# A change to a kernel

A Trainium2 kernel in raw Bass. Each change is traced through the code before it is run; then its result is given, and at the end why.

## The inputs

From the reference program:

~~~python
D_MODEL = 1024
BATCH = 1
SEQ = 512
DEPTH = 2
HEAD_DIM = 64
ROT_DIM = HEAD_DIM // 4
ROPE_THETA = 500000.0
NORM_EPS = 1e-6
Q_BLOCK = 128
NEG_INF = -1e30
FORCED = 1e9
NSA_HEADS = 4
NSA_CMP_LEN = 32
NSA_CMP_STRIDE = 16
NSA_CMP_HIDDEN = 256
NSA_SLC_LEN = 64
NSA_TOPK = 16
NSA_WINDOW = 512
NSA_W = NSA_HEADS * HEAD_DIM
S5_GROUPS = 16
S5_GROUP_CH = 16
S5_W = S5_GROUPS * S5_GROUP_CH
S5_STATE = 64
GDN_HEADS = 4
GDN_CONV = 4
GDN_CHUNK = 64
GDN_W = GDN_HEADS * HEAD_DIM
SB_HEADS = 4
SB_W = SB_HEADS * HEAD_DIM
N_BRANCH = 4
BRANCH_W = NSA_W
D_FF = 256 * math.ceil(8 * D_MODEL / (3 * 256))
IN_SPLITS = (NSA_W, 6 * HEAD_DIM, 3 * NSA_HEADS, S5_W, 3 * GDN_W, GDN_HEADS, GDN_HEADS, GDN_W, 3 * SB_W, N_BRANCH * D_MODEL)
D_IN = sum(IN_SPLITS)
IN_OFFSETS = tuple(int(v) for v in np.cumsum(IN_SPLITS)[:-1])
kernel_name = "hybrid_nsa_s5_gdn_stickbreaking_block"
~~~

The reference program's inputs, by name, type and shape:

~~~text
x: float32 [1, 512, 1024]
positions: int32 [1, 512]
attn_norm: float32 [2, 1024]
w_in: float32 [2, 1024, 6804]
nsa_q_norm: float32 [2, 64]
nsa_k_norm: float32 [2, 3, 64]
nsa_cmp_pos: float32 [2, 2, 32, 64]
nsa_cmp_k_w1: float32 [2, 2048, 256]
nsa_cmp_k_w2: float32 [2, 256, 64]
nsa_cmp_v_w1: float32 [2, 2048, 256]
nsa_cmp_v_w2: float32 [2, 256, 64]
s5_lam_re: float32 [2, 16, 64]
s5_lam_im: float32 [2, 16, 64]
s5_log_dt: float32 [2, 16]
s5_b_re: float32 [2, 16, 64, 16]
s5_b_im: float32 [2, 16, 64, 16]
s5_c_re: float32 [2, 16, 16, 64]
s5_c_im: float32 [2, 16, 16, 64]
s5_d: float32 [2, 256]
s5_glu_w: float32 [2, 256, 512]
gdn_conv_w: float32 [2, 4, 768]
gdn_a_log: float32 [2, 4]
gdn_dt_bias: float32 [2, 4]
gdn_o_norm: float32 [2, 64]
w_branch: float32 [2, 4, 256, 1024]
w_out: float32 [2, 1024, 1024]
ffn_norm: float32 [2, 1024]
w_gate: float32 [2, 1024, 2816]
w_up: float32 [2, 1024, 2816]
w_down: float32 [2, 2816, 1024]
~~~

## The kernel

This version passes the check below. Parts that the changes do not touch are left out, as marked.

~~~python
from contextlib import ExitStack
import concourse.bass as bass
import numpy as np
from concourse import mybir
ALU = mybir.AluOpType
ACT = mybir.ActivationFunctionType
AX_X = mybir.AxisListType.X
F32 = mybir.dt.float32
I32 = mybir.dt.int32
BF16 = mybir.dt.bfloat16
F32R = mybir.dt.float32r
P = 128
# ... lines 13 to 16 left out
DEPTH = 2
HD = 64
FF = 2816
FT = FF // P
# ... lines 21 to 36 left out
LATER = ([(f"z{i}", [(O_Z + P * i, P)]) for i in range(2)]
# ... lines 38 to 40 left out
         + [(f"sb{i}", [(O_SB + P * i, P)]) for i in range(4)])
TILES = FIRST + LATER
KEPT = [f"gdn{i}" for i in range(6)] + ["kskw", "vsvw", "q0", "q1", "u0", "u1", "sb0", "sb1", "sb2", "sb3", "z0", "z1"]
TI = {name: i for i, name in enumerate(KEPT)}
NPJ = len(KEPT)
GATES = [f"gate{g}" for g in range(4 * KT)]
FILL = {"blocks": [1, 1, 1, 1, 1, 1, 1, 1], "hidden": 1, "gelu": 1, "gsum": 2, "qk": 1, "grow": 1,
        "turn": 0, "skq": 2, "level": [0, 0, 0, 0, 1, 0], "chunk": [1, 1, 1, 0], "oss": 1,
        "s5": [3, 2], "glu": 2, "sb": [2, 1, 1, 1, 1], "norms": 1, "rot": 2,
# ... lines 50 to 55 left out
BEFORE_NSA = GLU_AT + sum(FILL["sb"])
# ... lines 57 to 63 left out
def _slabs():
# ... lines 65 to 70 left out
    for f in range(FT):
# ... lines 72 to 77 left out
PER_LAYER = {"ab_exp": 2, "ab_ready": 3, "abc_done": 2, "args_ready": 4, "at_part": 4, "blocks_ready": 4,
             "bpad_ready": 2, "br_ps": 24, "br_taken": 32, "bt_ps": 6, "bt_taken": 6, "bu_ps": 2, "cmp1_ps": 1,
# ... lines 80 to 87 left out
             "ot_ps": 4, "p_ready": 32, "pack_loaded": 32, "pc_ready": 1, "pct_ps": 4, "pct_ready": 4,
# ... lines 89 to 107 left out
NPK = _pack_columns()
C_AT = NPK - 512
# ... lines 110 to 125 left out
ALL = NAMES * DEPTH
NALL = len(ALL)
SLABS = [{n: layer * NSLAB + i for n, i in SLAB.items()} for layer in range(DEPTH)]
# ... lines 129 to 141 left out
def program(nc, a_x, a_pos, a_const, a_pack, a_w, a_gates, a_out):
    with ExitStack() as ctx:
        sems = []
        def sem(name):
            s = ctx.enter_context(nc.semaphore(name))
            sems.append(s)
            return s
        PS = [ctx.enter_context(nc.psum_tensor(f"bank{i}", [P, 512], F32)) for i in range(8)]
        place = {}
        top = [nc.sbuf_base]
        def sb(name, shape, dt=F32, at=None, skip=0):
            size = int(np.prod(shape[1:])) * (2 if dt == BF16 else 4)
            if at is None:
                place[name] = top[0] = -(-top[0] // 32) * 32
                top[0] += size
            else:
                place[name] = place[at] + skip
# ... lines 159 to 165 stand in the diff
        gload = sb("gload", [P, 4, 4, S], at="hH")
        raw = sb("raw", [P, RING, KT, P])
        wH = sb("wH", [P, SPLIT, KT, P], F32R)
        wL = sb("wL", [P, SPLIT, KT, P], F32R)
        cosT = sb("cosT", [P, S])
        sinT = sb("sinT", [P, S])
        small = sb("small", [P, 632])
        negm16 = sb("negm16", [P, P], BF16)
        id16 = sb("id16", [P, P], BF16)
        kcv = sb("kcv", [P, 96])
        state = sb("state", [P, 2, P])
        powers = sb("powers", [P, 128])
        arena = sb("arena", [P, 12288])
        comp = sb("comp", [P, 4, S])
        bt = sb("bt", [P, 8, 2, P], at="comp")
        pj = sb("pj", [P, NPJ, S])
        sbv = sb("sbv", [P, NT, 256])
        gst = sb("gst", [P, 2, S])
        oH = sb("oH", [P, 8, S], F32R, at="arena")
        oL = sb("oL", [P, 8, S], F32R, at="arena", skip=4 * 4096)
        mH = sb("mH", [P, KT, S], F32R, at="pj")
        mLow = sb("mLow", [P, KT, S], F32R, at="pj", skip=4 * 4096)
        hidH = sb("hidH", [P, FT, S], F32R, at="arena")
        hidL = sb("hidL", [P, FT, S], F32R, at="pj")
# ... lines 190 to 206 left out
        q = {n: sem(n) for n in """
            pack_loaded slab_done proj_taken dve_step act_step
            bpad_ready bt_ps bt_taken abc_done sm_ps sm_ready trig_done
# ... lines 210 to 250 left out
        vn3 = arena[:, 4096:4480].rearrange("p (i b e) -> p i b e", i=2, b=3)
        vn = vn3[:, :, 0::2, :]
        vn_cols = arena[:, 4096:4480].rearrange("p (i c) -> p i c", i=2)
        wt = arena[:, 4608:5632].rearrange("p (t i c) -> p t i c", t=4, i=2)
        o_raw = arena[:, 0:1024].rearrange("p (i s) -> p i s", i=2)
        o_sq = arena[:, 1024:2048].rearrange("p (i s) -> p i s", i=2)
        o_rs = arena[:, 2048:3072].rearrange("p (i s) -> p i s", i=2)
        z_th = arena[:, 3072:4096].rearrange("p (i s) -> p i s", i=2)
        gdn_out = pj[:, TI["z0"]:TI["z0"] + 2, :]
        s5_out = pj[:, TI["u0"]:TI["u0"] + 2, :]
        sb_out = pj[:, TI["sb0"]:TI["sb0"] + 2, :]
        nsa_out = pj[:, TI["q0"]:TI["q0"] + 2, :]
        mixed = [nsa_out, s5_out, gdn_out, sb_out]
        MERGE = (1, 2, 3, 0)
        OUT_AT = {(1, 0): 1, (1, 1): 2, (2, 0): 4, (2, 1): 5, (3, 0): 6, (3, 1): 7, (0, 0): 0, (0, 1): 3}
        def half(h):
            return slice(HD * (h % 2), HD * (h % 2) + HD)
# ... lines 268 to 274 stand in the diff
        aT_flat = arena[:, 8192:10240]
        rs1 = arena[:, 1024:1536]
        hs = arena[:, 4096:8192].rearrange("p (k s) -> p k s", k=KT)
        sq, sq_acc = arena[:, 11264:12288].rearrange("p (a s) -> p a s", a=2), comp[:, 0, :]
        rope_sin, rope_cos, rope_r = gst[:, 0, :], gst[:, 1, :], arena[:, 2048:2560]
        def small_cols(x):
            return x.rearrange("p k c -> p (k c)")[:, 0:KT * 20]
        th = arena[:, 0:3072].rearrange("p (t s) -> p t s", t=6)
        sqk = mT_flat.rearrange("p (t s) -> p t s", t=4)
        rqk = mY_flat.rearrange("p (t s) -> p t s", t=4)
        cx, ct, cmp_flat = comp[:, 0, 0:124], comp[:, 0, 128:252], comp[:, 0, 256:380]
        cmp_h = cmp_flat.rearrange("p (c n) -> p c n", c=4)
        cmpT = comp[:, 1, :]
        kc_s, kc_r = comp[:, 0, 384:415], comp[:, 0, 416:447]
        kcT, vc = kcv[:, 0:NCMP], kcv[:, 32:96]
        cmp_w = [[x.rearrange("p (c n) -> p c n", c=4) for x in xs] for xs in (
            [arena[:, 4096 + 1024 * j:5120 + 1024 * j] for j in range(4)],
# ... lines 292 to 297 left out
        a_re, a_im = (powers[:, 24 * i:24 * i + 24].rearrange("p (m i) -> p m i", m=3) for i in range(2))
# ... lines 299 to 301 left out
        bp0 = pj[:, TI["vsvw"], :].rearrange("p (r i s) -> p r i s", r=2, i=8)
# ... lines 303 to 311 left out
        gy_out = gy.rearrange("p k (j t) -> p k j t", t=4)
        def sb_z(h, kb):
            return arena[:, 2048 * (h % 2) + S * kb:2048 * (h % 2) + S * kb + S]
        def sb_sp(h, kb):
            return arena[:, 4096 + 2048 * (h % 2) + S * kb:4096 + 2048 * (h % 2) + S * kb + S]
        def sb_e(n):
            return pj[:, n % 4, :]
        nqn, nqr, nsq, nrs = tiles(0, 3), tiles(1536, 3), tiles(3072, 3), tiles(4608, 3)
        kpad = (tiles(6144, 2), pj[:, 4:6, :])
        nts = nsq
        nP, npt = (tiles(7168, 4), pj[:, 0:4, :]), tiles(9216, 4)
        nvt = arena[:, 11264:11776].rearrange("p (t c) -> p t c", t=4)
        npc_flat = arena[:, 4608:5104]
        npc = npc_flat.rearrange("p (u n) -> p u n", u=16)
        npct = arena[:, 5120:5632]
        nO, nO2 = arena[:, 5632:5888], arena[:, 5888:6144]
        PTN = [sum(m // 2 + 1 for m in range(k)) for k in range(2 * NT + 1)]
# ... lines 329 to 335 stand in the diff
            @block.sync
            def _(sp):
                sp.dma_start(pack[:, 0:KT], a_pack[0, :, 0:KT]).then_inc(x_loaded[0], 16)
                sp.dma_start(raw[:, 0].rearrange("p k c -> p (k c)")[:, 0:KT * 20], a_w[0, :, 0:KT * 20])\
                  .then_inc(slab_loaded[0], 16)
                sp.dma_start(raw[:, 1], a_w[1].rearrange("p (k c) -> p k c", k=KT)).then_inc(slab_loaded[1], 16)
                for n in range(4):
                    sp.dma_start(xT[:, 2 * n:2 * n + 2, :], a_x[:, 2 * n:2 * n + 2, :]).then_inc(x_loaded[n], 16)
                sp.dma_start(const[:, 0:P], a_const[:, 0:P]).then_inc(x_loaded[3], 16)
                for s in range(RING):
                    sp.wait_ge(slab_taken[s], 1)
                    sp.dma_start(raw[:, s], a_w[RING + s].rearrange("p (k c) -> p k c", k=KT)).then_inc(slab_loaded[s], 16)
# ... lines 348 to 354 stand in the diff
                        sp.dma_start(raw[:, s], a_w[r * RING + s].rearrange("p (k c) -> p k c", k=KT))\
                          .then_inc(slab_loaded[s], 16)
                of = nth(DEPTH - 1)
                for dt in range(KT):
                    sp.wait_ge(*of("dn_taken", dt + 1))
                    sp.dma_start(a_out[:, dt, :], xT[:, dt, :]).then_inc(s_out, 16)
                for s in range(RING):
                    sp.wait_ge(slab_loaded[s], 16 * (NALL // RING))
            @block.tensor
            def _(pe):
                for layer in range(DEPTH):
                    of, slabs = nth(layer), SLABS[layer]
                    mm = nc.tensor.matmul
                    used = [layer * NSLAB]
                    def raw_slab(name):
                        i = slabs[name]
# ... lines 371 to 384 left out
                    def mm3(out, a, b, start, stop):
                        mm(out, a[0], b[0], start=start, stop=False)
                        mm(out, a[0], b[1], start=False, stop=False)
                        return mm(out, a[1], b[0], start=False, stop=stop)
# ... lines 389 to 433 left out
                    for k in range(KT):
# ... lines 435 to 441 left out
                        if k == (3 if layer else KT - 1):
# ... lines 443 to 445 left out
                            mm(PS[5][:, :], ones, sq_acc, start=True, stop=True).then_inc(q["ss_ps"], 1)
# ... lines 447 to 473 left out
                    for kv, blocks in enumerate((bk, bv)):
                        for j in range(4):
# ... lines 476 to 481 left out
                            for c in range(4):
                                last = mm(PS[6 + kv][32 * c:32 * c + 32, 0:256], blocks[:, 4 * j + c, :], cmp_w[kv][j][:, c, :],
# ... lines 484 to 487 left out
                    for c in range(4):
                        last = mm(PS[5][:, 31 * c:31 * c + 31], cmpT[:, P * c:P * c + P], cst("stack")[:, 0:NCMP],
                                  start=True, stop=True)
                    last.then_inc(q["cmp_nat"], 1)
                    fill(FILL["gelu"])
                    w = raw_slab("cw2")
                    pe.wait_ge(*of("cmp_hid", 1))
                    for hc in range(2):
                        mm(PS[7][:, 128:159], w[:, P * hc:P * hc + P], cmp_h[:, hc, :], start=(hc == 0), stop=(hc == 1))
                    for hc in range(2):
                        last = mm(PS[7][0:31, 192:256], cmp_h[:, 2 + hc, :], w[:, 256 + HD * hc:256 + HD * hc + HD],
                                  start=(hc == 0), stop=(hc == 1))
                    raw_used(last, "cw2")
                    pe.wait_ge(*of("head_sq", 1))
                    mm(PS[7][:, 320:351], blk, kc_s, start=True, stop=True).then_inc(q["head_ss"], 1)
                    def block_products(g):
                        for i in range(4 * g, 4 * g + 4):
# ... lines 505 to 511 stand in the diff
                        pe.wait_ge(*of("bt_taken", c + 1))
                        for i in range(2 * c, 2 * c + 2):
                            for r in range(2):
                                last = nc.tensor.transpose(PS[(7, 2)[c % 2]][:, (2 * (i % 2) + r) * P:(2 * (i % 2) + r + 1) * P],
                                                           bpad[:, r, i].rearrange("p t s -> p (t s)"), ident)
                        last.then_inc(q["bt_ps"], 1)
                    fill(FILL["gsum"])
                    pe.wait_ge(*of("ab_ready", 3))
                    mm(PS[2][:, 0:16], cst("le"), g16, start=True, stop=True)
                    mm(PS[2][:, 16:32], ones, g16, start=True, stop=True).then_inc(q["gsum_ps"], 1)
                    for i in range(4):
                        pe.wait_ge(*of("sqk_ready", i + 1))
                        if i == 3:
                            pe.wait_ge(*of("rstd_ready", 1))
                        mm(PS[3 + i][:, :], blk, mT_flat[:, S * i:S * i + S], start=True, stop=True).then_inc(q["qkss_ps"], 1)
                    fill(FILL["qk"])
                    pe.wait_ge(*of("bpad_ready", 1))
# ... lines 529 to 532 left out
                    for b in range(4):
                        pe.wait_ge(*of("qk_rstd", b + 1))
                        for j, (tt, h) in enumerate(UNITS[4 * b:4 * b + 4]):
                            last = mm(PS[3 + b][:, P * j:P * j + P], g16[:, 4 * tt + h:4 * tt + h + 1].broadcast_to([P, P]),
# ... lines 537 to 553 left out
                    for other, done in ((2, "skk_ps"), (0, "skq_ps")):
                        for b in range(4):
# ... lines 556 to 559 left out
                            for j, (tt, h) in enumerate(UNITS[4 * b:4 * b + 4]):
                                last = mm(PS[3 + b][:, P * j:P * j + P], cv[half(h), 2 + h // 2, P * tt:P * tt + P],
# ... lines 562 to 570 left out
                    def y_product(n):
# ... lines 572 to 578 left out
                        for j in range(4):
                            last = mm(PS[2 + n % 2][:, P * j:P * j + P], mL[:, 4 * b + j, :], mU[:, 4 * b + j, :],
# ... lines 581 to 589 left out
                    def u_product(n):
# ... lines 591 to 595 left out
                        for j in range(4):
                            last = mm(PS[4 + n % 2][:, P * j:P * j + P], mT[:, 4 * b + j, :], mY[:, 4 * b + j, :],
# ... lines 598 to 616 left out
                    for tt in range(NT):
                        bank = PS[2 + tt]
                        for h in range(H):
                            last = mm(bank[half(h), P * (h // 2):P * (h // 2) + P], kbg[:, tt, HD * h:HD * h + HD],
                                      mU[:, unit(tt, h), :], start=True, stop=True)
                        last.then_inc(q["wt_ps"], 1)
                    def chunk_values(tt):
                        if tt >= 2:
                            pe.wait_ge(*of("vn_ready", tt - 1))
                        for h in range(H):
                            mm(PS[2 + tt % 2][:, HD * h:HD * h + HD], mU[:, unit(tt, h), :], vb[:, tt, HD * h:HD * h + HD],
# ... lines 628 to 630 left out
                    for tt in range(NT):
                        pe.wait_ge(*of("st_ready", 4 * tt + 1))
                        for i in range(2):
                            last = mm(PS[2 + tt % 2][:, P * i:P * i + P], wt[:, tt, i, :], state[:, i, :],
# ... lines 635 to 640 left out
                        for i in range(2):
                            mm(PS[6 + tt % 2][:, P * i:P * i + P], state[:, i, :], qd[:, i, P * tt:P * tt + P],
                               start=(i == 0), stop=False, skip_group_check=True)
                        pe.wait_ge(*of("vn_ready", tt + 1))
                        for i in range(2):
                            last = mm(PS[4 + tt % 2][:, P * i:P * i + P], kdec[:, tt, P * i:P * i + P], vn[:, i, :, :],
                                      start=True, stop=True)
                        last.then_inc(q["su_ps"], 1)
                        for h in range(H):
                            c = HD * (h % 2)
                            last = mm(PS[6 + tt % 2][:, P * (h // 2):P * (h // 2) + P], vn_cols[:, h // 2, c:c + P],
# ... lines 652 to 656 left out
                    for i in range(2):
                        pe.wait_ge(*of("head_sq", 1 + i + 1))
                        mm(PS[2 + i][:, :], blk, o_sq[:, i, :], start=True, stop=True).then_inc(q["head_ss"], 1)
                    fill(FILL["oss"])
                    pe.wait_ge(*of("head_rstd", 3))
                    pe.wait_ge(*of("st_ready", 17))
                    pe.wait_ge(*of("u_chunks", NT))
                    for g in range(2):
                        for r in range(2):
                            for i in range(4):
                                last = mm(PS[2 + 2 * g + r][:, P * i:P * i + P], bt[:, 4 * g + i, r, :], uc[:, 4 * g + i, :],
                                          start=True, stop=True)
                        last.then_inc(q["bu_ps"], 1)
                    pe.wait_ge(*of("o_taken", NT))
                    for i in range(8):
                        mm(PS[6 + i // 4][:, P * (i % 4):P * (i % 4) + P], tT[:, i, :], uc[:, i, :],
                           start=(i % 4 == 0), stop=False, skip_group_check=True)
                    for g in range(2):
                        fill(FILL["s5"][g])
# ... lines 676 to 682 stand in the diff
                    fill(FILL["glu"])
                    pe.wait_ge(*of("gy_ready", 2))
                    w = raw_slab("glu").rearrange("p (k c) -> p k c", k=2)
                    for m in range(4):
                        for k in range(2):
                            last = mm(PS[4 + m][:, :], w[:, k, P * m:P * m + P], gy[:, k, :], start=(k == 0), stop=(k == 1))
                    raw_used(last, "glu")
                    def sb_scores(n):
                        h, kb = n // 4, 3 - n % 4
                        if n >= 2:
                            pe.wait_ge(*of("z_copied", n - 1))
                        i = h // 2
                        mm(PS[2 + n % 2][:, 0:S - P * kb], pjt[f"sb{2 + i}"][half(h), P * kb:P * kb + P],
                           pjt[f"sb{i}"][half(h), P * kb:S], start=True, stop=True).then_inc(q["sbz_ps"], 1)
                    def sb_sums(n):
                        h, kb = n // 4, 3 - n % 4
# ... lines 699 to 702 left out
                        for j in range(kb, NT):
                            last = mm(out[:, P * (j - kb):S - P * kb], cst("ge") if j == kb else ones,
                                      sb_sp(h, j)[:, P * j:S], start=(j == kb), stop=(j == NT - 1), skip_group_check=True)
                        last.then_inc(q["cum_ps"], 1)
                    def sb_values(h):
# ... lines 708 to 710 left out
                        for kb in range(NT):
                            last = mm(PS[6 + h % 2][half(h), P * kb:S], sbv[:, kb, HD * h:HD * h + HD],
                                      sb_z(h, kb)[:, P * kb:S], start=(kb == 0), stop=(kb == NT - 1), skip_group_check=True)
                        last.then_inc(q["sbpv_ps"], 1)
                    for h in range(H + 1):
# ... lines 716 to 723 left out
                        fill(FILL["sb"][h])
                        if h:
                            sb_values(h - 1)
                    for i in range(3):
                        pe.wait_ge(*of("head_sq", 3 + i + 1))
                        mm(PS[2 + i][:, :], blk, nsq[:, i, :], start=True, stop=True).then_inc(q["head_ss"], 1)
# ... lines 730 to 733 left out
                    for i in range(3):
                        pe.wait_ge(*of("qn_ready", i + 1))
                        mm(PS[2 + i][:, :], cst("rot"), nqn[:, i, :], start=True, stop=True).then_inc(q["rot_ps"], 1)
                    for par in range(2):
                        for tt in range(NT):
                            for i in range(2):
                                c = NCMP * (2 * tt + i)
                                last = mm(PS[6 + par][:, c:c + NCMP], nqn[HD * par:HD * par + HD, i, P * tt:P * tt + P],
# ... lines 742 to 759 left out
                    def nsa_scores(m, heads):
                        qt, br = m // 2, m % 2
                        wid = P * (qt + 1)
                        for h in heads:
# ... lines 764 to 767 left out
                            mm(out[:, 0:wid], nqr[:, h // 2, P * qt:P * qt + P], kpad[h % 2][:, br, 0:wid],
                               start=True, stop=False, skip_group_check=True)
                            mm(out[:, wid - P:wid], id16[:, :], negm16[:, :], start=False, stop=True,
# ... lines 771 to 777 left out
                    for m in range(2 * NT):
# ... lines 779 to 792 left out
                        if br == 0:
# ... lines 794 to 796 left out
                            for h in range(H):
                                last = mm(PS[6][:, 256 + HD * h:256 + HD * h + HD], npct[0:NCMP, P * h:P * h + P],
                                          vc[0:NCMP, :], start=True, stop=True)
                        pe.wait_ge(*of("pt_ready", PTN[m] + qt + 1))
                        for h in range(H):
                            for kb in range(qt + 1):
                                last = mm(PS[6 + br][:, HD * h:HD * h + HD], npt[:, kb, P * h:P * h + P],
# ... lines 804 to 837 left out
                    mm(PS[0][:, :], ones, hs2[:, KT - 1, :], start=True, stop=True).then_inc(q["ss_ps"], 1)
                    for f in range(1, FT):
# ... lines 840 to 849 left out
                    for dt in range(KT):
# ... lines 851 to 853 left out
                        elif dt == 0:
                            pe.wait_ge(*of("hid_tmp", FT - 2))
                        for j in range(3):
                            w = slab(f"dn{dt}_{j}")
                            n = min(KT, FT - KT * j)
# ... lines 859 to 866 left out
            def _(a):
                act = nc.scalar.activation
                chain, split = [0], [0]
                for layer in range(DEPTH):
                    of, slabs = nth(layer), SLABS[layer]
                    def step(ins):
                        chain[0] += 1
                        ins.then_inc(q["act_step"], 1)
                        a.wait_ge(q["act_step"], chain[0])
# ... lines 876 to 964 left out
                    for i, (name, _) in enumerate(FIRST):
# ... lines 966 to 976 left out
                        if i == 2:
# ... lines 978 to 981 left out
                            a.wait_ge(*of("pack_loaded", 32))
# ... lines 983 to 1092 left out
                    for h in range(H + 1):
# ... lines 1094 to 1115 left out
                        fill(FILL["sb"][h])
# ... lines 1117 to 1172 left out
                        high_to(ahead(slabs[f"br{dt}"]))
                    a.wait_ge(*of("merged_sum", KT))
                    act(mH[:, KT - 1, :], mtmp[:, (KT - 1) % 2, 0, :], ACT.Copy).then_inc(q["merged_high"], 1)
                    nxt = nth(layer + 1)
                    for k in range(KT):
                        high_to(ahead(slabs[f"out{k}"]))
                        a.wait_ge(*of("xo_ready", k + 1))
                        act(hH[:, k, :], xT[:, k, :], ACT.Copy, scale=prm("fn")[:, k:k + 1]).then_inc(q["h_high"], 1)
                        act(hs2[:, k, :], xT[:, k, :], ACT.Square).then_inc(q["sq_ready"], 1)
                    high_to(ahead(slabs["fg0"]))
                    a.wait_ge(*of("ss_ps", 2))
                    rsqrt(rs2, PS[0][:, :], D, q["rstd_ready"])
                    for f in range(FT):
                        a.wait_ge(*of("ga_ready", 2 * f + 1))
                        act(ft[:, f % 2, :], fa[:, f % 2, :], ACT.Tanh, scale=0.5).then_inc(q["fg_tanh"], 1)
                        high_to(ahead(slabs[f"fg{f}"]))
# ... lines 1189 to 1204 stand in the diff
                        high_to(ahead(slabs[f"dn{dt}_2"]))
            @block.vector
            def _(v):
                chain = [0]
                for layer in range(DEPTH):
                    of, slabs = nth(layer), SLABS[layer]
                    tt_, ts, stt = nc.vector.tensor_tensor, nc.vector.tensor_scalar, nc.vector.scalar_tensor_tensor
                    M, A_, SU = ALU.mult, ALU.add, ALU.subtract
                    def step(ins):
                        chain[0] += 1
                        ins.then_inc(q["dve_step"], 1)
                        v.wait_ge(q["dve_step"], chain[0])
                    split = [layer * NSLAB + POOL_END]
                    def low_to(end):
                        while split[0] < min(end, (layer + 1) * NSLAB):
                            i = split[0]
                            split[0] += 1
                            v.wait_ge(q["w_high"], ORD[i] + 1)
                            tt_(wL[:, ORD[i] % SPLIT], raw[:, i % RING], wH[:, ORD[i] % SPLIT].bitcast(F32), SU)\
                                .then_inc(slab_taken[i % RING], 1)
                    def low(out, x, high):
                        return tt_(out, x, high.bitcast(F32), SU)
                    def late_low(k, of):
                        v.wait_ge(*of("h_high", k + 1))
                        stt(hL[:, k, :], xT[:, k, :], prm("an")[:, k:k + 1], hH[:, k, :].bitcast(F32), M, SU)\
# ... lines 1230 to 1269 left out
                    v.wait_ge(*of("pack_loaded", 32))
# ... lines 1271 to 1274 left out
                    if layer == 0:
                        v.wait_ge(s_const, 32)
                        step(v.tensor_copy(rope_cos, cosT[:, :].bitcast(I32)))
                        step(ts(rope_sin, rope_cos, cst("freq"), None, M))
                        step(ts(rope_r, rope_sin, INV_2PI, ROUND, M, A_))
                        step(ts(rope_cos, rope_r, ROUND, None, SU))
                        for c in (C1, C2, C3):
                            step(stt(rope_sin, rope_cos, -c, rope_sin, M, A_))
                        step(ts(rope_sin, rope_sin, -3.1415925, 3.1415925, ALU.max, ALU.min))
                        step(stt(rope_cos, rope_sin, -1.0, rope_sin, M, ALU.max))
                        step(ts(negm16[:, :], cst("lt"), NEG, None, M))
                        step(v.tensor_copy(id16[:, :], ident))
                    v.memset(state[:, :, :], 0.0).then_inc(q["st_ready"], 1)
                    lre, lim = prm("lre"), prm("lim")
                    v.wait_ge(*of("trig_done", 1))
                    step(tt_(theta, lim, dt5, M))
                    step(tt_(lrdt, lre, dt5, M))
                    step(ts(tmp1, theta, INV_2PI, ROUND, M, A_))
                    step(ts(tmp1, tmp1, ROUND, None, SU))
                    step(stt(thr, tmp1, -C1, theta, M, A_))
                    step(stt(thr, tmp1, -C2, thr, M, A_))
                    step(stt(thr, tmp1, -C3, thr, M, A_))
                    step(ts(thr, thr, -3.1415925, 3.1415925, ALU.max, ALU.min))
                    stt(thabs, thr, -1.0, thr, M, ALU.max).then_inc(q["abc_done"], 1)
                    step(ts(uh, thr, INV_2PI, ROUND12, M, A_))
                    step(ts(uh, uh, ROUND12, None, SU))
                    step(stt(ul, uh, -C1, thr, M, A_))
# ... lines 1302 to 1308 stand in the diff
                    step(tt_(tmp1, lim, lim, M))
                    step(tt_(den, den, tmp1, A_))
                    step(v.reciprocal(den, den))
                    v.wait_ge(*of("trig_done", 4))
                    ar, ai = a_re[:, 0, :], a_im[:, 0, :]
                    tt_(mag4, mag, mag, M)
                    tt_(ar, mag, cosa, M)
                    step(tt_(ai, mag, sina, M))
                    tt_(mag4, mag4, mag4, M)
                    step(ts(abr, ar, 1.0, None, SU))
                    tt_(tmp1, abr, lre, M)
                    step(tt_(tmp2, ai, lim, M))
                    step(tt_(fre, tmp1, tmp2, A_))
                    tt_(f_re[:, 4, :], fre, den, M)
                    tt_(tmp1, ai, lre, M)
                    step(tt_(tmp2, abr, lim, M))
                    step(tt_(fim, tmp1, tmp2, SU))
                    step(tt_(f_im[:, 4, :], fim, den, M))
                    def times_a(*pairs):
# ... lines 1328 to 1333 left out
                        for n, (_, _, re, im) in enumerate(pairs):
                            tt_(re, pow_tmp[:, 4 * n], pow_tmp[:, 4 * n + 1], SU)
                            last = tt_(im, pow_tmp[:, 4 * n + 2], pow_tmp[:, 4 * n + 3], A_)
                        step(last)
                    for n in range(4):
                        pairs = [(f_re[:, 4 - n, :], f_im[:, 4 - n, :], f_re[:, 3 - n, :], f_im[:, 3 - n, :])]
                        if n < 2:
                            pairs.append((a_re[:, n, :], a_im[:, n, :], a_re[:, n + 1, :], a_im[:, n + 1, :]))
                        times_a(*pairs)
                    def turns(stage, f, g, tmp, t, hi, lo):
                        if stage == 0:
                            step(tt_(tmp, t, hi, M))
                        elif stage == 1:
                            step(ts(g, tmp, ROUND, None, A_))
                            step(ts(g, g, ROUND, None, SU))
                        elif stage == 2:
                            step(tt_(f, tmp, g, SU))
# ... lines 1351 to 1353 left out
                        elif stage == 4:
                            step(ts(g, f, ROUND, None, A_))
                            step(ts(g, g, ROUND, None, SU))
                        elif stage == 5:
                            step(tt_(f, f, g, SU))
                        else:
                            return stt(g, f, -1.0, f, M, ALU.max)
                    def conv(i):
# ... lines 1362 to 1364 left out
                        step(ts(o, x, w[:, 3:4], None, M))
# ... lines 1366 to 1371 left out
                    step(ts(e_sig, e_sig, 1.0, None, A_))
# ... lines 1373 to 1377 left out
                        conv(i)
                    for i in range(6):
                        v.wait_ge(*of("tanh_ready", i + 1))
                        stt(cv[:, i, :], th[:, i, :], 1.0, cv[:, i, :], A_, M).then_inc(q["silu_ready"], 1)
                    v.wait_ge(*of("silu_ready", 6))
                    v.memset(arena[:, 2048:4096], 0.0)
                    v.memset(pj[:, TI["vsvw"], :], 0.0)
                    b1, b2 = (arena[:, 640 * j:640 * j + 640].rearrange("p (m i c) -> p m i c", m=5, i=8) for j in range(2))
                    b_re, b_im = (prm(n).rearrange("p (i c) -> p i c", i=8).unsqueeze(1).broadcast_to([P, 5, 8, 16])
                                  for n in ("bre", "bim"))
                    fr, fi = (x.unsqueeze(3).broadcast_to([P, 5, 8, 16]) for x in (f_re, f_im))
                    for r, (x, y, op) in enumerate(((b_re, b_im, SU), (b_im, b_re, A_))):
                        tt_(b1, x, fr, M)
                        step(tt_(b2, y, fi, M))
                        for h in range(2):
                            at, c = half(h), slice(16 * h, 16 * h + 16)
# ... lines 1394 to 1408 stand in the diff
                    step(tt_(ct, cx, cx, M))
                    step(ts(ct, ct, GELU_A, 1.0, M, A_))
                    tt_(ct, ct, cx, M).then_inc(q["cmp_arg"], 1)
                    v.wait_ge(*of("cmp_exp", 1))
                    step(stt(ct, ct, 1.0, cx, A_, M))
                    ts(cmp_flat, ct, 0.5, None, M).then_inc(q["cmp_hid"], 1)
                    v.wait_ge(*of("gsum_ps", 1))
                    step(nc.vector.tensor_copy(small[:, GC0:GC0 + 32], PS[2][:, 0:32]))
                    tt_(kdc, gl, gc, SU).then_inc(q["gsum_taken"], 1)
                    v.wait_ge(*of("head_rstd", 1))
                    stt(kcT, kcT, prm("kn0"), kc_r, M, M).then_inc(q["kc_ready"], 1)
                    for i in range(4):
                        v.wait_ge(*of("qk_rstd", i + 1))
                        stt(cv[:, i, :], cv[:, i, :], 0.125 if i < 2 else 1.0, rqk[:, i, :], M, M).then_inc(q["qk_ready"], 1)
                    def take_blocks(g):
                        v.wait_ge(*of("bt_ps", g + 1))
# ... lines 1425 to 1434 left out
                    v.wait_ge(*of("bpad_ready", 2))
# ... lines 1436 to 1438 left out
                    for b in range(4):
                        v.wait_ge(*of("grow_ps", b + 1))
                        for j, (tt, h) in enumerate(UNITS[4 * b:4 * b + 4]):
                            c = gc[:, 4 * tt + h:4 * tt + h + 1]
                            ps = PS[3 + b][:, P * j:P * j + P]
                            ts(mL[:, 4 * b + j, :], ps, c, 0.0, SU, ALU.max)
                            last = ts(mY[:, 4 * b + j, :], ps, c, 0.0, SU, ALU.min)
# ... lines 1446 to 1451 left out
                    def per_token(x, tt):
                        return x[:, tt:tt + 2, :].unsqueeze(3).broadcast_to([P, 2, 4, HD])
# ... lines 1454 to 1477 left out
                    def four(x):
                        return x.unsqueeze(1).broadcast_to([P, 4, P])
                    def bank4(b):
                        return PS[b][:, :].rearrange("p (u c) -> p u c", u=4)
                    for b in range(4):
# ... lines 1483 to 1486 left out
                        tt_(mU[:, u, :], four(ident), mY[:, u, :], SU).then_inc(q["u0_ready"], 1)
# ... lines 1488 to 1492 left out
                    def u_update(n):
                        u = slice(4 * (n % 4), 4 * (n % 4) + 4)
                        v.wait_ge(*of("du_ps", n + 1))
                        tt_(mU[:, u, :], mU[:, u, :], bank4(4 + n % 2), SU).then_inc(q["u_ready"], 1)
# ... lines 1497 to 1505 left out
                    s5_turns = [s5_sin, s5_cos, s5_tmp, cst("t").unsqueeze(1).broadcast_to([P, 8, P])]
                    s5_turns += [x.unsqueeze(2).broadcast_to([P, 8, P]) for x in (uh, ul)]
# ... lines 1508 to 1531 left out
                    for g in range(2):
# ... lines 1533 to 1541 left out
                        step(tt_(m3, m3, m4, SU))
                        for z, w in ((zr, m1), (zi, m3)):
                            for i in range(4):
                                c = slice(P * i, P * i + P)
                                last = v.tensor_tensor_scan(z[:, c], mag4[:, 4 * g + i:4 * g + i + 1].broadcast_to([P, P]), w[:, c], 0.0, M, A_)
# ... lines 1547 to 1551 left out
                        tt_(m1, m1, m2, SU)
                        tt_(m3, m3, m4, A_).then_inc(q["x_ready"], 1)
                    for i in range(2):
                        v.wait_ge(*of("y5_sq", i + 1))
                        step(ts(y5b[:, i, :], y5b[:, i, :], GELU_A, 1.0, M, A_))
# ... lines 1557 to 1565 left out
                    for i in range(2):
                        v.wait_ge(*of("y5_tanh", 2 + i + 1))
                        step(stt(y5b[:, i, :], y5b[:, i, :], 1.0, PS[4 + i][:, :], A_, M))
                        ts(s5_out[:, i, :], y5b[:, i, :], 0.25, None, M).then_inc(q["s5_done"], 1)
# ... lines 1570 to 1625 left out
                    cm = [cst(n).rearrange("p (t n) -> p t n", t=NT).unsqueeze(2).broadcast_to([P, NT, 2, NCMP])
# ... lines 1627 to 1632 left out
                    tt_(npc, npc, nc1.unsqueeze(2).broadcast_to([P, 16, NCMP]), SU).then_inc(q["cmp_arg"], 1)
# ... lines 1634 to 1638 left out
                    step(ts(nc1, nc1, 1e-30, None, ALU.max))
# ... lines 1640 to 1644 left out
                    tt_(npc, npc, nc1.unsqueeze(2).broadcast_to([P, 16, NCMP]), M).then_inc(q["pc_ready"], 1)
                    def combine(qt):
# ... lines 1647 to 1656 left out
                        step(tt_(o4, PS[6][:, 0:256].rearrange("p (h e) -> p h e", h=4),
                                 f[:, 0, :].unsqueeze(2).broadcast_to([P, 4, HD]), M))
                        step(tt_(nO, nO, PS[6][:, 256:512], A_))
                        step(tt_(w4, PS[7][:, 0:256].rearrange("p (h e) -> p h e", h=4),
                                 f[:, 1, :].unsqueeze(2).broadcast_to([P, 4, HD]), M))
# ... lines 1662 to 1709 left out
                    def ffn_input(k):
                        v.wait_ge(*of("h_high", 2 * KT + k + 1))
                        stt(hL[:, k, :], xT[:, k, :], prm("fn")[:, k:k + 1], hH[:, k, :].bitcast(F32), M, SU)\
# ... lines 1713 to 1727 left out
                    for f in range(FT):
# ... lines 1729 to 1744 left out
                    for dt in range(KT):
# ... lines 1746 to 1749 left out
                        if layer + 1 < DEPTH:
# ... lines 1751 to 1754 left out
            def _(g):
                tt_, M, A_, SU = nc.gpsimd.tensor_tensor, ALU.mult, ALU.add, ALU.subtract
                for layer in range(DEPTH):
                    of, slabs = nth(layer), SLABS[layer]
                    split = [layer * NSLAB]
                    def low_to(end):
                        while split[0] < end:
# ... lines 1762 to 1769 left out
                            tt_(l, x, h.bitcast(F32), SU).then_inc(slab_taken[i % RING], 1)
# ... lines 1771 to 1774 left out
                    g.wait_ge(*of("pack_loaded", 32))
                    for src, dst, pos in ((t2k, bk, prm("posk")), (t2v, bv, prm("posv"))):
                        g.memset(dst[:, :, NCMP:32], 0.0)
                        for x in range(2):
                            view = src[:, 16 * x:16 * x + 496].rearrange("p (n b t) -> p b n t", b=8, t=2)[:, :, :, 0]
                            tt_(dst[:, 8 * x:8 * x + 8, 0:NCMP], view,
                                pos[:, 8 * x:8 * x + 8].unsqueeze(2).broadcast_to([P, 8, NCMP]), A_)\
# ... lines 1782 to 1785 left out
                    for b in range(4):
                        u = slice(4 * b, 4 * b + 4)
                        g.wait_ge(*of("dexp_ready", 2 * b + 2))
                        tt_(mL[:, u, :], mL[:, u, :], cst("gt").unsqueeze(1).broadcast_to([P, 4, P]), M)\
                            .then_inc(q["dmask_ready"], 1)
                        tt_(mY[:, u, :], mY[:, u, :], cst("le").unsqueeze(1).broadcast_to([P, 4, P]), M)\
# ... lines 1792 to 1794 left out
                        for x in range(2):
                            be = sig[:, t0 + x, 12 + par:15 + par:2] if par == 0 else sig[:, t0 + x, 13:16:2]
                            last = tt_(mL[:, 4 * b + 2 * x:4 * b + 2 * x + 2, :], mL[:, 4 * b + 2 * x:4 * b + 2 * x + 2, :],
                                       be.unsqueeze(2).broadcast_to([P, 2, P]), M)
# ... lines 1799 to 1837 left out
        with nc.Block() as block:
            @block.sync
            def _(sp):
                sp.wait_ge(s_out, 16 * KT)
def _slab_cols(w, ranges):
    x = np.concatenate([w[:, a:a + n] for a, n in ranges], axis=1)
    return x.reshape(KT, P, -1).transpose(1, 0, 2)
def _stream(i, l):
    out = np.zeros((NSLAB + 8, P, KT * P), np.float32)
# ... lines 1847 to 1862 left out
    put("cw2", np.concatenate([np.concatenate([w2k, w2k], axis=2).reshape(P, 256), w2v.reshape(P, 128)], axis=1))
# ... lines 1864 to 1867 left out
    for dt in range(KT):
        c = slice(P * dt, P * dt + P)
        put(f"br{dt}", np.ascontiguousarray(br[:, :, :, c]))
        put(f"out{dt}", _slab_cols(i["w_out"][l], [(P * dt, P)]))
        dn = i["w_down"][l][:, c].reshape(FT, P, P).transpose(1, 0, 2)
        for j in range(3):
            put(f"dn{dt}_{j}", dn[:, KT * j:KT * j + KT])
    for f in range(FT):
# ... lines 1876 to 1878 left out
def _weights(i):
    w = [_stream(i, l) for l in range(DEPTH)]
    return np.concatenate([x[:NSLAB] for x in w] + [x[NSLAB:] for x in w])
def _pack(i, l):
    out = np.zeros((P, NPK), np.float32)
    def put(name, x):
        at, n = PK[name]
        out[:, at:at + n] = x.reshape(P, n)
    two = lambda x: np.concatenate([x, x])
    put("an", i["attn_norm"][l].reshape(KT, P).T)
    put("fn", i["ffn_norm"][l].reshape(KT, P).T)
    put("qn", two(i["nsa_q_norm"][l]))
    kn = i["nsa_k_norm"][l]
    put("kn12", np.concatenate([kn[1], kn[2]]))
    put("kn0", two(kn[0]))
    put("on", two(i["gdn_o_norm"][l]))
    for name, x in (("posk", i["nsa_cmp_pos"][l, 0]), ("posv", i["nsa_cmp_pos"][l, 1])):
        put(name, x.reshape(16, P).T)
    def states(x):
        return np.moveaxis(x.reshape((8, P) + x.shape[2:])[PAIR], 0, 1)
    put("lre", states(i["s5_lam_re"][l]))
    put("lim", states(i["s5_lam_im"][l]))
# ... lines 1901 to 1911 stand in the diff
    for name, x in (("alog", i["gdn_a_log"][l]), ("dtb", i["gdn_dt_bias"][l])):
        put(name, np.broadcast_to(np.tile(x, NT), (P, 4 * NT)))
    return out
def _constants():
    out = np.zeros((P, NCK), np.float32)
    def put(name, x):
        at, n = CK[name]
        out[:, at:at + n] = np.asarray(x, np.float32).reshape(P, n)
    r, c = np.arange(P)[:, None], np.arange(P)[None, :]
    put("ident", r == c)
    put("ones", np.ones((P, P)))
    put("blk", r // HD == c // HD)
    put("le", r <= c)
    put("ge", r >= c)
    put("lt", r < c)
    put("gt", r > c)
    lev = np.zeros((P, 7, P))
# ... lines 1929 to 1932 left out
    rot = np.zeros((P, P))
# ... lines 1934 to 1939 left out
    f = np.float32(500000.0) ** (-np.arange(half, dtype=np.float32) / np.float32(half))
    freq = np.zeros(P, np.float32)
# ... lines 1942 to 1944 left out
    put("stack", (r % 32 == np.arange(32)[None, :]) & (r % 32 < NCMP))
    t = P * np.arange(NT)[None, :, None] + np.arange(P)[:, None, None]
    ok = 16 * np.arange(NCMP)[None, None, :] + 31 <= t
    put("c01", ok)
    put("cneg", np.where(ok, 0.0, NEG))
    put("t", np.broadcast_to(4 * np.arange(P), (P, P)))
    return out
def kernel(**inputs):
    import concourse.bacc as bacc
    from concourse.bass_utils import run_bass_kernel_spmd
    i = {k: np.asarray(v) for k, v in inputs.items()}
    arrays = {
        "x": np.ascontiguousarray(i["x"][0].T.reshape(KT, P, S).transpose(1, 0, 2)),
        "pos": np.ascontiguousarray(np.broadcast_to(i["positions"].reshape(1, S), (P, S))),
        "constants": _constants(),
        "params": np.stack([_pack(i, l) for l in range(DEPTH)]),
# ... lines 1961 to 1968 left out
    return np.ascontiguousarray(np.asarray(got).transpose(1, 0, 2).reshape(D, S).T)[None]
~~~

## The check

Each version is built for the chip and then run in the instruction-level simulator with its race detector on. The run must end, and the outputs must be finite and agree with the reference within bounds. A version can fail by a data race, a semaphore race, a deadlock, NaN or inf, wrong values, a read of memory that it has not written, or a refusal by the build. The simulator fills memory that was never written with NaN and refuses most reads of bytes that still belong to an earlier tile. The race detector takes semaphore waits and drains, with what follows from them, as order. Queue order serves between TensorE's matmuls and transposes, except in the row-tile case below; on another engine it does not order a compute instruction's write after an earlier compute instruction's read, whatever the distance. It also counts as data races, when nothing orders them, two engines on one PSUM bank and 32-partition quadrant, reads included; two matmuls from different row tiles of one tiling mode into one bank and quadrant; and two Pool instructions in which different Q7 cores both read or both write the same 16 partitions, the cores being counted from each operand's start partition. A wait on an engine's compute instruction covers its earlier compute instructions. Most reads of SBUF or PSUM bytes last written under another tensor's name are refused, padding included.

## Change 1, to the kernel above

~~~diff
--- before.py
+++ after.py
@@ -159,7 +159,7 @@
             return nc.alloc_sbuf_tensor_at(name, shape, dt, offset=place[name])
         const = sb("const", [P, NCK])
         pack = sb("pack", [P, C_AT])
-        vt = sb("vt", [P, 4, 32, 2, 8])
+        vt = sb("vt", [P, 2, 8, 4, 32])
         xT = sb("xT", [P, KT, S])
         hH = sb("hH", [P, KT, S], F32R)
         hL = sb("hL", [P, KT, S], F32R)
@@ -268,7 +268,7 @@
         (dt5, theta, lrdt, tmp1, thr, thabs, uh, ul, den, mag, sina, cosa, abr, abi, tmp2, fre, fim) = s5c[:17]
         q8 = scol(384 + 8 * 17, 1)
         mag4 = s5c[18]
-        c_flat = vt[:, 0].rearrange("p s r i -> p (s r i)")
+        c_home = vt[:, :, :, 0, :].rearrange("p r i s -> p (r i) s")
         nm, nsum, nfac, nc1 = scol(544, 32), scol(576, 32), scol(608, 8), scol(616, 16)
         GC0 = 272
         mLowflat, mU_flat, mT_flat, mY_flat = (arena[:, 2048 * i:2048 * (i + 1)] for i in range(4))
@@ -329,7 +329,7 @@
         mtmp = arena[:, 8192:12288].rearrange("p (a m s) -> p a m s", a=2, m=4)
         hs2 = arena[:, 8192:12288].rearrange("p (k s) -> p k s", k=KT)
         ft, fa, fh = comp[:, 0:2, :], comp[:, 2:4, :], tiles(11264, 2)
-        crot_flat = vt[:, 1:4].rearrange("p m s r i -> p (m s r i)")
+        crot_flat = vt[:, :, :, :, :].rearrange("p r i m s -> p (r i m s)")
         rs2 = crot_flat[:, 0:512]
         fb = crot_flat[:, 512:1536].rearrange("p (a s) -> p a s", a=2)
         with nc.Block() as block:
@@ -348,7 +348,7 @@
                 sp.dma_start(const[:, P:NCK], a_const[:, P:NCK]).then_inc(s_const, 16)
                 sp.dma_start(cosT[:, :].bitcast(I32), a_pos).then_inc(s_const, 16)
                 sp.dma_start(pack[:, KT:C_AT], a_pack[0, :, KT:C_AT]).then_inc(q["pack_loaded"], 16)
-                sp.dma_start(c_flat, a_pack[0, :, C_AT:NPK]).then_inc(q["pack_loaded"], 16)
+                sp.dma_start(c_home, a_pack[0, :, C_AT:NPK].rearrange("p (x s) -> p x s", s=32)).then_inc(q["pack_loaded"], 16)
                 with sp.Fori(2, NALL // RING) as r:
                     for s in range(RING):
                         sp.wait_ge(slab_taken[s], r)
@@ -505,7 +505,7 @@
                             for r in range(2):
                                 for t in range(4):
                                     out = PS[(7, 2)[g]][32 * t:32 * t + 32, P * (i % 4) + 32 * t:P * (i % 4) + P]
-                                    last = mm(out, bp0[:, r, i, :], vt[:, 0:4 - t, :, r, i].rearrange("p m s -> p (m s)"),
+                                    last = mm(out, bp0[:, r, i, :], vt[:, r, i, 0:4 - t, :].rearrange("p m s -> p (m s)"),
                                               start=(r == 0), stop=(r == 1))
                         last.then_inc(q["bt_ps"], 1)
                     def turn_inputs(c):
@@ -676,7 +676,7 @@
                         pe.wait_ge(*of("x_ready", g + 1))
                         for i in range(4):
                             for r in range(2):
-                                last = mm(PS[6 + g][:, P * i + 1:P * i + P], vt[:, :, :, r, 4 * g + i].rearrange("p m s -> p (m s)"),
+                                last = mm(PS[6 + g][:, P * i + 1:P * i + P], vt[:, r, 4 * g + i, :, :].rearrange("p m s -> p (m s)"),
                                           s5_m(g, 2 * r)[:, P * i:P * i + P - 1], start=False, stop=(r == 1),
                                           skip_group_check=True)
                         last.then_inc(q["y5_ps"], 1)
@@ -1189,16 +1189,17 @@
                         a.wait_ge(*of("hid_tmp", f + 1))
                         act(hidH[:, f, :], fh[:, f % 2, :], ACT.Copy).then_inc(q["hid_high"], 1)
                         high_to(ahead(slabs[f"fu{f}"]))
+                        if f == FT - 1 and layer + 1 < DEPTH:
+                            a.wait_ge(*nxt("pack_loaded", 16))
+                            a.dma_start(c_home, a_pack[layer + 1, :, C_AT:NPK].rearrange("p (x s) -> p x s", s=32))\
+                                .then_inc(q["pack_loaded"], 16)
                         if f == 1 and layer + 1 < DEPTH:
                             a.wait_ge(*of("h_ready", 3 * KT))
                             a.dma_start(pack[:, :], a_pack[layer + 1, :, 0:C_AT]).then_inc(q["pack_loaded"], 16)
-                            a.dma_start(c_flat, a_pack[layer + 1, :, C_AT:NPK]).then_inc(q["pack_loaded"], 16)
                     for dt in range(KT):
                         for j in range(2):
                             high_to(ahead(slabs[f"dn{dt}_{j}"]))
                         if layer + 1 < DEPTH:
-                            if dt == 0:
-                                a.wait_ge(*nxt("pack_loaded", 32))
                             a.wait_ge(*of("dn_taken", dt + 1))
                             late_high(dt, nxt)
                             late_square(dt, nxt)
@@ -1302,7 +1303,7 @@
                     step(stt(ul, uh, -C2, ul, M, A_))
                     step(stt(ul, uh, -C3, ul, M, A_))
                     step(ts(ul, ul, INV_2PI, None, M))
-                    step(ts(vt[:, 0, :, 1, :], vt[:, 0, :, 1, :], -1.0, None, M))
+                    step(ts(vt[:, 1, :, 0, :], vt[:, 1, :, 0, :], -1.0, None, M))
                     step(ts(prm("cw"), prm("cw"), 0.5, None, M))
                     step(ts(q8, prm("qn"), 0.125, None, M))
                     step(tt_(den, lre, lre, M))
@@ -1394,15 +1395,15 @@
                             tt_(bp0[at, r, :, c], b1[at, 4], b2[at, 4], op)
                             last = tt_(bpad[at, r, :, :, c].rearrange("p i t s -> p t i s"), b1[at, 0:4], b2[at, 0:4], op)
                         step(last)
-                    r1, r2 = (arena[:, 768 * j:768 * j + 768].rearrange("p (m s i) -> p m s i", m=3, s=32) for j in range(2))
-                    cr, ci = (vt[:, 0, :, r, :].unsqueeze(1).broadcast_to([P, 3, 32, 8]) for r in range(2))
-                    pr, pi = (x.unsqueeze(2).broadcast_to([P, 3, 32, 8]) for x in (a_re, a_im))
+                    r1, r2 = (arena[:, 768 * j:768 * j + 768].rearrange("p (m i s) -> p m i s", m=3, i=8) for j in range(2))
+                    cr, ci = (vt[:, r, :, 0, :].unsqueeze(1).broadcast_to([P, 3, 8, 32]) for r in range(2))
+                    pr, pi = (x.unsqueeze(3).broadcast_to([P, 3, 8, 32]) for x in (a_re, a_im))
                     tt_(r1, cr, pr, M)
                     step(tt_(r2, ci, pi, M))
-                    step(tt_(vt[:, 1:4, :, 0, :], r1, r2, A_))
+                    step(tt_(vt[:, 0, :, 1:4, :].rearrange("p i m s -> p m i s"), r1, r2, A_))
                     tt_(r1, ci, pr, M)
                     step(tt_(r2, cr, pi, M))
-                    tt_(vt[:, 1:4, :, 1, :], r1, r2, SU).then_inc(q["bpad_ready"], 1)
+                    tt_(vt[:, 1, :, 1:4, :].rearrange("p i m s -> p m i s"), r1, r2, SU).then_inc(q["bpad_ready"], 1)
                     tt_(tT, ident.unsqueeze(1).broadcast_to([P, 8, P]), prm("dsk").unsqueeze(2).broadcast_to([P, 8, P]), M)\
                         .then_inc(q["bpad_ready"], 1)
                     v.wait_ge(*of("cmp1_ps", 1))
@@ -1901,11 +1902,11 @@
     put("ldt", states(np.repeat(i["s5_log_dt"][l][:, None], HD, axis=1)))
     put("bre", states(i["s5_b_re"][l]))
     put("bim", states(i["s5_b_im"][l]))
-    both = np.zeros((P, 32, 2, 8), np.float32)
+    both = np.zeros((P, 2, 8, 32), np.float32)
     for r, name in enumerate(("re", "im")):
         c = states(i[f"s5_c_{name}"][l].transpose(0, 2, 1))
-        both[0:HD, 0:16, r] = c[0:HD].transpose(0, 2, 1)
-        both[HD:P, 16:32, r] = c[HD:P].transpose(0, 2, 1)
+        both[0:HD, r, :, 0:16] = c[0:HD]
+        both[HD:P, r, :, 16:32] = c[HD:P]
     put("c", both)
     put("dsk", np.tile(i["s5_d"][l].reshape(8, 32)[PAIR].T, (4, 1)))
     put("cw", i["gdn_conv_w"][l].T.reshape(6, P, 4).transpose(1, 0, 2))
~~~

### Trace

1. Hunks, in order.
- `vt` goes from `[P, 4, 32, 2, 8]` (m, s, r, i) to `[P, 2, 8, 4, 32]` (r, i, m, s).
- `c_flat` becomes `c_home`, the m = 0 slots as `[P, 16, 32]`.
- `crot_flat` covers all of `vt`, not m = 1..3. `rs2` and `fb` are cut from it.
- The layer 0 C load goes through `c_home`.
- The block product moving operand is re-indexed.
- The y5 stationary operand is re-indexed.
- ACT: the next layer's C load moves from f == 1 to f == FT - 1 behind `pack_loaded` 16, and the wait for 32 at dt == 0 goes.
- DVE negation is re-indexed.
- DVE rotation (`r1`, `r2`, `cr`, `pr`, outputs) is re-indexed.
- Host packing of `both` is re-ordered.

2. `vt` size. 4·32·2·8 = 2048 and 2·8·4·32 = 2048 floats, 8192 bytes per partition either way. No later tensor moves.

3. `c_home`. `vt[:, :, :, 0, :]` has steps r 1024, i 128, s 1. Merging (r i) needs 8·128 = 1024, which holds, so the view is 16 rows of 32 floats with step 128. The source `"p (x s) -> p x s", s=32` takes 512 columns as 16 by 32. Both sides have 128 partitions in dim 0 and a contiguous last dim of 128 bytes. The Trainium skill's DMA page limits HWDGE to 65,535 descriptors per engine; here there are 8 partitions × 16 = 128, plus completion. The transfer is legal.

4. Host order. `states` moves the pair axis to position 1, so `c` is `[128, 8, 16]` in (state, i, channel). The old code transposed to (channel, i) for a slot `[64, 16, 8]`; the new slot `both[0:HD, r, :, 0:16]` is `[64, 8, 16]` and takes `c[0:HD]` directly. The flat order r, i, s gives row x = 8r + i, exactly the (r i) of `c_home`. Lower partitions fill s 0..15, upper ones 16..31, as before. Values agree.

5. Does the negation still hit the imaginary half? Old `vt[:, 0, :, 1, :]` was m = 0, r = 1; new `vt[:, 1, :, 0, :]` is r = 1, m = 0. It does, and `step` makes DVE wait on the result.

6. Rotation shapes. `r1` is `[P, 3, 8, 32]` over 768 floats: 3·8·32 = 768. `cr` is `[P, 8, 32]` with steps 128 and 1, broadcast over m. `pr` comes from `a_re` `[P, 3, 8]` with `unsqueeze(3)`, giving `[P, 3, 8, 32]`. The output `vt[:, 0, :, 1:4, :]` is `[P, 8, 3, 32]`, permuted to `[P, 3, 8, 32]` with steps 32, 128, 1. All four agree.
Is the operand legal? It needs three free dims that cannot merge. The instruction layout named in the Trainium skill's page on DVE operands is `s3s3d3_tt`, three 3-D patterns. The retained `tt_(bpad[at, r, :, :, c].rearrange("p i t s -> p t i s"), ...)` already writes such a permuted three-free-dim output, so the form fits.
Order: each `r1`/`r2` pair ends in `step`, whose wait covers the earlier `tt_`; the r = 0 output also ends in `step`, so rewriting `r1` comes after its read. The r = 1 output increments `bpad_ready`. Inputs are m = 0 and outputs m = 1..3, hence disjoint. Signs (A_, then SU) are untouched.

7. PE operands. For block products, `vt[:, r, i, 0:4 - t, :]` at t = 0 is 128 contiguous floats and at t = 3 is 32. The output width is P - 32t: 128, 96, 64, 32. The flattening (m s) equals the old order. For y5, `vt[:, r, 4 * g + i, :, :]` is 128 contiguous floats, again in (m s) order, with r and i in the right places for g = 1, i = 3 (index 7). Banks are unchanged.
First reads: m = 1..3 are written before the first `bpad_ready` increment, and PE has `pe.wait_ge(*of("bpad_ready", 1))` after `fill(FILL["qk"])`. Lines 529 to 532, which follow it, are left out.

8. The overlay. Question: `rs2` is now flat 0..511 and `fb` 512..1535. Row k of 128 floats holds m = 0 in its first 32, so `rs2` covers the C slots of r = 0, i 0..3 and `fb` those of r = 0, i 4..7 and r = 1, i 0..3. Are C's readers done when ACT writes `rs2`?
`rsqrt(rs2, PS[0][:, :], ...)` follows `a.wait_ge(*of("ss_ps", 2))`, set by PE's `mm(PS[0][:, :], ones, hs2...)` late in the layer. The y5 matmuls are earlier on PE, and they and the block products read `vt` there. A wait on PE covers earlier PE work, and by the PSUM page MATMULs complete in program order. DVE's reads of C precede `bpad_ready`, which PE awaited. So overwriting C is ordered.

9. The opposite direction: does the next layer's C land on a live `rs2` or `fb`? At the old place, f == 1, it would have. The new place is after `a.wait_ge(*of("hid_tmp", f + 1))` with f = FT - 1 = 21, thus `hid_tmp` 22. That semaphore announces `fh`, which ACT copies to `hidH`, the finished hidden value. The lines that compute `fh` (1729 to 1744) are left out, but a finished hidden value must already have consumed gate, up and `rs2`, so their last reads precede the increment. `mH`, `hidH` and the down product use no part of `vt` in printed lines. ACT's own write of `rs2` reached DVE through `rstd_ready` before `hid_tmp`. The sequencer passes its wait before issuing the DMA. Closed as far as printed lines go.

10. Semaphore values. In layer 0, SP's two loads give 32. At f == 1 ACT issues the pack load: 32 to 48. At f == 21 it waits for `nxt("pack_loaded", 16)` = 32 + 16 = 48.
Could other increments meet that wait? The two initial loads were already awaited at 32 by ACT (`a.wait_ge(*of("pack_loaded", 32))`), and only the pack load is in flight; the C load is issued after the wait. So 48 means all 16 engines of the pack load. The DMA page warns of two transfers in flight sharing one semaphore; here they are now serialised. The C load then takes it to 64, awaited by ACT, DVE and Pool in layer 1 as `of("pack_loaded", 32)`. The f == 1 block is met 20 trips before f == 21, although it stands lower in the text, so nothing deadlocks. At layer 1 neither block runs.

11. The removed wait for 32 at dt == 0. What relied on it? `late_high` and `late_square` use `xT` and, by DVE's counterpart, `prm("an")`, which is in `pack`, columns 0 to C_AT. ACT has waited for 48 before any dt, so those bytes have landed. DVE's `late_low` waits on `h_high`, set by ACT after that, so it inherits the order. C itself is first used in layer 1 by the negation, after DVE's `v.wait_ge(*of("pack_loaded", 32))`. No reader of C loses its cover.

12. Layer 1 reuse. DVE writes m = 1..3 where `fb` and `rs2` lay; their reads precede `hid_tmp` and several awaited `step`s. All bytes are under the one name `vt`, and the 48 rows of m = 1..3 are rewritten before PE reads them. C slots in the upper part of `vt`, flat 1536..2047, are never overlaid but are reloaded too.

13. Forecast. No fault shows in layout, legality, order or counts. The riskiest new access is the C load into bytes shared with `rs2` and `fb`; it is closed by `a.wait_ge(*of("hid_tmp", f + 1))` at f == FT - 1. The remaining doubt is in the left-out FFN lines. The version is expected to pass.

Verdict before the run: it passes the check (chance of passing: 88 in 100).

### Result

The version passed the check. It also gave the right result on a Trainium2 chip.

## Why change 1 passed

A near version failed with a semaphore race:

~~~text
SemaphoreRace: Activation (I-11323) waits for semaphore $118 pack_loaded >= 48, which can be met by Activation (I-11114) (incremented it to 48) and also by Activation (I-11315) (incremented it to 64): on hardware the wait may pass after either.
~~~

From that version to this one:

~~~diff
--- before.py
+++ after.py
@@ -1191,4 +1191,5 @@
                         high_to(ahead(slabs[f"fu{f}"]))
                         if f == FT - 1 and layer + 1 < DEPTH:
+                            a.wait_ge(*nxt("pack_loaded", 16))
                             a.dma_start(c_home, a_pack[layer + 1, :, C_AT:NPK].rearrange("p (x s) -> p x s", s=32))\
                                 .then_inc(q["pack_loaded"], 16)
@@ -1200,6 +1201,4 @@
                             high_to(ahead(slabs[f"dn{dt}_{j}"]))
                         if layer + 1 < DEPTH:
-                            if dt == 0:
-                                a.wait_ge(*nxt("pack_loaded", 16))
                             a.wait_ge(*of("dn_taken", dt + 1))
                             late_high(dt, nxt)
~~~

The place most easily broken is the completion count of the two next-layer loads, which share `pack_loaded`. In layer 0 the initial loads bring it to 32, the pack load issued at `f == 1` brings it to 48, and the C load issued at `f == FT - 1` brings it to 64.

ACT needs the pack load before it uses `pack` for the next layer. This version puts `a.wait_ge(*nxt("pack_loaded", 16))` immediately before the C load, so when the wait for 48 is met only the pack load can have supplied the count.

The near version had the same wait at `dt == 0`, after both loads were issued. Its message names that wait, Activation (I-11323) for `>= 48`, with two possible suppliers: I-11114 to 48 and I-11315 to 64. The deciding rule is in the message, and the Trainium skill's DMA page agrees: engines finish independently, so two DMAs in flight on one semaphore can fill each other's count.

The second risk is that C now shares bytes with `rs2` and `fb`. The C load follows `a.wait_ge(*of("hid_tmp", f + 1))` at the last f, when the hidden values are finished; the lines computing them are left out. C's readers end before `rsqrt(rs2, ...)`, behind `ss_ps`.

The trace in hindsight. The forecast was right. Step 10 decided it: it counted 32, 48 and 64, and saw that the C load is issued only after the wait for 48. The near version's message confirms those totals and that danger. Step 9 inferred from left-out lines that `fb` and `rs2` are consumed before `hid_tmp`, and step 7 left the call of the block products unseen; step 11 relied on `late_high`, whose body is not printed. The result settles these doubts for the race detector, and the chip run gave the right result. Removing the wait before the C load altogether was not run.

To carry over. When one of two DMA loads that share a semaphore is moved, check that each wait for an intermediate total stands before the next load on that semaphore is issued, or that the increments of that load are ordered after those the wait counts.
